# A change to a kernel

A Trainium2 kernel in raw Bass. Each change is traced through the code before it is run; then its result is given, and at the end why.

## The inputs

From the reference program:

~~~python
D_MODEL = 1024
BATCH = 1
SEQ = 512
DEPTH = 2
HEAD_DIM = 64
N_HEADS = D_MODEL // HEAD_DIM
HEADS_PER_MIXER = N_HEADS // 4
GROUP_W = HEADS_PER_MIXER * HEAD_DIM
D_MIX = 4 * GROUP_W
D_FF = 2816
Q_BLOCK = 128
ROPE_THETA = 10000.0
LN_EPS = 1e-5
NORM_EPS = 1e-6
NEG = -1e30
DIFF_QK_DIM = HEAD_DIM // 2
GDN_CONV = 4
GDN_CHUNK = 64
CMP_BLOCK = 32
CMP_STRIDE = 16
CMP_HIDDEN = 256
SLC_BLOCK = 64
SLC_TOPN = 16
WINDOW = 512
FORCE = 1e4
PROJ_SIZES = ((HEADS_PER_MIXER * DIFF_QK_DIM,) * 4 + (GROUP_W,)
              + (GROUP_W,) * 4 + (HEADS_PER_MIXER,) * 2
              + (GROUP_W,) + (HEAD_DIM,) * 6 + (3 * HEADS_PER_MIXER,)
              + (GROUP_W,) * 3)
P_TOTAL = sum(PROJ_SIZES)
kernel_name = 'hybrid_parallel_head_groups_block'
~~~

The reference program's inputs, by name, type and shape:

~~~text
x: float32 [1, 512, 1024]
w_in: float32 [2, 1024, 3220]
w_out: float32 [2, 1024, 1024]
ffn1_w_gu: float32 [2, 1024, 5632]
ffn1_w_down: float32 [2, 2816, 1024]
ffn2_w_gu: float32 [2, 1024, 5632]
ffn2_w_down: float32 [2, 2816, 1024]
ln1_g: float32 [2, 1024]
ln1_b: float32 [2, 1024]
ln2_g: float32 [2, 1024]
ln2_b: float32 [2, 1024]
ln3_g: float32 [2, 1024]
ln3_b: float32 [2, 1024]
diff_lam_q1: float32 [2, 32]
diff_lam_k1: float32 [2, 32]
diff_lam_q2: float32 [2, 32]
diff_lam_k2: float32 [2, 32]
diff_subln_g: float32 [2, 64]
gdn_conv_w: float32 [2, 4, 768]
gdn_a_log: float32 [2, 4]
gdn_dt_bias: float32 [2, 4]
gdn_norm_g: float32 [2, 64]
nsa_pe_k: float32 [2, 32, 64]
nsa_pe_v: float32 [2, 32, 64]
nsa_cmp_k_w1: float32 [2, 2048, 256]
nsa_cmp_k_w2: float32 [2, 256, 64]
nsa_cmp_v_w1: float32 [2, 2048, 256]
nsa_cmp_v_w2: float32 [2, 256, 64]
~~~

## The kernel

This version passes the check below. Parts that the changes do not touch are left out, as marked.

~~~python
import math
from contextlib import ExitStack
import numpy as np
import concourse.bass as bass
from concourse import mybir
F32 = mybir.dt.float32
F32R = mybir.dt.float32r
BF16 = mybir.dt.bfloat16
ALU = mybir.AluOpType
ACT = mybir.ActivationFunctionType
AX = mybir.AxisListType
P = 128
SEQ, DM, DEPTH, DFF = 512, 1024, 2, 2816
T = SEQ // P
KD = DM // P
FC = DFF // P
H, HD, DQK = 4, 64, 32
CH = 64
NCMP = 31
# ... lines 20 to 22 left out
C_GQ, C_GZ, C_GA, C_GB, C_NQ = 768, 1536, 1792, 1796, 1800
C_NKC, C_NVC, C_NVS, C_NVW, C_GATE = 2056, 2120, 2248, 2376, 2440
C_SQ, C_SK, C_SV, C_END = 2452, 2708, 2964, 3220
GDN_W = 3 * H * HD
HW = C_END - GDN_W
# ... lines 28 to 30 left out
PROJ_COLS = [768, 1152, C_GZ, C_GZ + 422, C_GZ + 844, C_GZ + 1264, C_END]
PROJ_LOADS = list(zip(PROJ_COLS, PROJ_COLS[1:])) + [(0, 384), (384, 768)]
RING = 2
SLOT = KD * 2 * GU_W
FFN_LOADS = GU_LOADS + len(DOWN_LOADS)
MIX_LOADS = len(PROJ_LOADS) + 4
# ... lines 37 to 45 left out
FIRST_LOAD = (0, FFN_LOADS, FFN_LOADS + MIX_LOADS)
# ... lines 47 to 50 left out
LEVELS = 6
PARAM_ROWS = 24 + 16 + 16
# ... lines 53 to 58 stand in the diff
        return [(u, "q"), (u, "k"), (u, "kh")]
    h, e = divmod(n - NSA_STEPS, 2 * T)
# ... lines 61 to 69 left out
def attends_after(n):
    s = turned_after(n)
    if s is not None and STEPS[s][1] == T - 1 and STEPS[s][0] % 2:
        return STEPS[s][0] // 2
# ... lines 74 to 84 stand in the diff
        if n < len(STEPS):
# ... lines 86 to 91 stand in the diff
        g = attends_after(n)
        if g is not None:
# ... lines 94 to 136 left out
    at, n = {}, 0
    for name, w in widths:
        at[name] = (n, n + w)
# ... lines 140 to 142 left out
def constants():
    at, n = const_columns()
# ... lines 145 to 157 left out
    blk = np.arange(32)[None, None, :]
# ... lines 159 to 161 left out
    def rope(dim, scale):
        inv = (np.float32(10000.0) ** (-np.arange(0, dim, 2, dtype=np.float32) / dim)).astype(np.float32)
        ang = tok.astype(np.float32) * inv[None, None, :]
        cos, sin = np.cos(ang) * scale, np.sin(ang) * scale
        return cos, np.stack([-sin, sin], 2)
    for pre, dim in (("", HD), ("d", DQK)):
        for kind, scale in (("q", np.float32(dim ** -0.5)), ("k", np.float32(1))):
            cos, sin = rope(dim, scale)
# ... lines 170 to 183 left out
    def __init__(self, sem, per_layer, start=0):
        self.sem, self.per_layer, self.start = sem, per_layer, start
    def at(self, layer, n):
        return self.sem, layer * self.per_layer + (n + self.start)
def trunk_program(nc, a, out):
    items = mixer_items()
    number = {key: n for n, (key, _) in enumerate(items)}
    drainer = {key: who for key, who in items}
    rank, seen = {}, {"act": 0, "dve": 0}
    for key, who in items:
# ... lines 194 to 196 left out
    with ctx:
# ... lines 198 to 202 left out
        def sb(name, shape, dt=F32):
# ... lines 204 to 208 left out
        def sem(name, per_layer, start=0):
# ... lines 210 to 217 left out
        scratch = place("scratch", xT_at, [2 * KD * SEQ], F32)
# ... lines 219 to 222 left out
        w2 = sb("w2", [P, 2, 2, HD])
        stage = sb("stage", [P, P])
        parT = sb("parT", [P, PARAM_ROWS])
# ... lines 226 to 232 left out
        def const(name):
            return consts[:, cat[name][0]:cat[name][1]]
# ... lines 235 to 237 left out
        ident, identb = const("ident"), mask("ident")
# ... lines 239 to 245 left out
        cmx = cols(16)
        gate = cols(T * 12)
# ... lines 248 to 270 left out
        outT = area("mix", off["gmix"], 4 * SEQ).rearrange("p (s t) -> p s t", s=4)
        area("nsaT", off["mix"], 6 * SEQ)
        h_tok = area("h", off["nsaT"], T * HW).rearrange("p (t c) -> p t c", t=T)
        pair0 = off["h"]
        pairT = area("pairT", pair0, 4 * SEQ).rearrange("p (s t) -> p s t", s=4)
        prob = area("prob", off["pairT"], 3 * SEQ).rearrange("p (s t) -> p s t", s=3)
        raw = arena[:, pair0:pair0 + 6 * 515].rearrange("p (j t) -> p j t", j=6)
        conv = area("conv", off["prob"], 6 * SEQ).rearrange("p (j t) -> p j t", j=6)
        siluz = area("siluz", off["conv"], T * 256).rearrange("p (t c) -> p t c", t=T)
# ... lines 280 to 284 left out
        def stacked(u, kind):
            n = {"q": 0, "k": 1, "kh": 2}[kind]
            if u < 2 * H:
                return nsa_r[:, u // 2, :] if n == 0 else nsa_r[:, 3 + n, :] if u % 2 == 0 else win_r[:, n - 1, :]
            if u < UNITS:
                h = (u - 2 * H) // 2
                if n == 2:
                    return (diff0_r, nsa_r[:, 4:6, :], win_r, nsa_r[:, 4:6, :])[h][:, u % 2, :]
                return (pair_r, nsa_r)[h % 2][:, 2 * (u % 2) + n, :]
            return (pair_r, nsa_r)[(u - UNITS) % 2][:, n, :]
        def stack_rows(u, kind):
# ... lines 296 to 309 stand in the diff
        attT = [arena[:, off["mix"] + 3 * SEQ:off["mix"] + 3 * SEQ + 1280], scratch[:, 2560:3840]]
        g0 = off["mix"]
# ... lines 312 to 332 left out
        X = scratch[:, 6144:8192].rearrange("p (t c) -> p t c", t=T)
# ... lines 334 to 343 left out
        proj_used = sem("proj_used", len(PROJ_LOADS))
# ... lines 345 to 347 left out
        bank_filled = sem("bank_filled", len(items))
# ... lines 349 to 357 left out
        drained_act = sem("drained_act", seen["act"])
        conv_silu = sem("conv_silu", 1)
        gates_exp = sem("gates_exp", 1)
        cmp_exp = sem("cmp_exp", 1)
# ... lines 362 to 372 left out
        drained_dve = sem("drained_dve", seen["dve"])
        conv_done = sem("conv_done", 6)
        gates_in = sem("gates_in", 1)
        nsa_rotated = sem("nsa_rotated", 1)
        blocks_ready = sem("blocks_ready", 2)
        cmp_shifted = sem("cmp_shifted", 1)
        cmp_probs = sem("cmp_probs", 1)
# ... lines 380 to 385 left out
        dup_ready = sem("dup_ready", 1)
# ... lines 387 to 392 left out
        waits_taken = sem("waits_taken", 0)
# ... lines 394 to 396 left out
        def filled(layer, key):
            return bank_filled.at(layer, number[key] + 1)
        def drained(layer, key):
            s = drained_act if drainer[key] == "act" else drained_dve
            return s.at(layer, rank[key])
# ... lines 402 to 404 left out
        def slot_at(n):
            return ring[:, n % RING, :]
        def load_arrived(layer, n):
            return slot_loaded[n % RING].at(layer, 32 * (n // RING + 1))
# ... lines 409 to 453 left out
        def _(sp):
# ... lines 455 to 481 left out
            def ffn_loads(l, w):
# ... lines 483 to 493 left out
                for idx, (f0, f1) in enumerate(DOWN_LOADS):
# ... lines 495 to 497 left out
                    src = a["down"][w][l].rearrange("(f p) c -> p f c", p=P)[:, f0:f1, :]
                    sp.dma_start(dst, src).then_inc(slot_loaded[n % RING].sem, 32)
            def mixer_loads(l):
                n = FIRST_LOAD[1]
                for c0, c1 in PROJ_LOADS:
                    wait_slot_free(l, n)
                    dst = ring[:, n % RING, 0:KD * (c1 - c0)].rearrange("p (k c) -> p k c", k=KD)
# ... lines 505 to 528 left out
        def _(pe):
            mm, tr = nc.tensor.matmul, nc.tensor.transpose
# ... lines 531 to 584 left out
            def mixer(l):
                pe.wait_ge(*turned_lo.at(l, 8))
                nxt = [0]
                def fill(*key, narrow=False):
                    q = number[key]
                    assert q == nxt[0], (key, items[nxt[0]])
                    nxt[0] += 1
                    if narrow:
                        pe.sem_inc(waits_taken.sem, 1)
                    if q >= 8:
                        pe.wait_ge(*drained(l, items[q - 8][0]))
                    if narrow:
                        pe.sem_inc(waits_taken.sem, 1)
                    return PS[:, q % 8, :]
                def done(ins):
                    ins.then_inc(bank_filled.sem, 1)
# ... lines 601 to 607 stand in the diff
                        pe.wait_ge(*unit_lo.at(l, FIRST_UNIT[1] + 2 * g + kh + 1))
                        hi, lo, _ = unit_views(1, 2 * g + kh)
                        wv = [e.rearrange("p (k c) -> p k c", k=4) for e in (hi, lo)]
                        for i, b in enumerate(banks_):
                            for k in range(4):
# ... lines 613 to 615 left out
                                else:
                                    ins = split_mm(b[:, 0:w], [e[:, s_] for e in x_], [e[:, k, :] for e in wv],
                                                   kh + k == 0, kh * k == 3)
                            if kh:
# ... lines 620 to 629 stand in the diff
                        hi = at + (w if kind != "q" else 0)
                        if kind == "kh":
                            ins = tr(b[0:w, s_], parts[:, i, hi:hi + w].bitcast(F32), ident)
# ... lines 633 to 636 left out
                for s in range(8):
# ... lines 638 to 690 stand in the diff
                        h, br = divmod(u - 2 * H, 2)
# ... lines 692 to 696 left out
                def scores(n):
                    u, i = STEPS[n]
                    w = (i + 1) * P
                    if n >= NSA_STEPS and i == 0:
                        pe.wait_ge(*drained(l, ("tr", u, "k")))
                        pe.sem_inc(waits_taken.sem, 1)
                        pe.wait_ge(*drained(l, ("tr", u, "kh")))
# ... lines 704 to 717 left out
                def attend(g):
# ... lines 719 to 733 left out
                    for i in range(T):
                        for k in range(i + 1):
# ... lines 736 to 741 stand in the diff
                        for u, kind in turns_after(n):
# ... lines 743 to 748 stand in the diff
                        attend(attends_after(n))
# ... lines 750 to 756 left out
                for m in range(H * T + 2):
                    if m < H * T:
                        h, j = m // T, T - 1 - m % T
                        if m % T == 0:
                            pe.wait_ge(*drained(l, ("tr", UNITS + h, "k")))
                            pe.wait_ge(*drained(l, ("tr", UNITS + h, "kh")))
# ... lines 763 to 828 left out
                for m in range(LEVELS * T + 1):
# ... lines 830 to 839 left out
                    if m - 1 >= T:
                        lev, i = divmod(m - 1, T)
                        t1 = T1[:, (m - 1) % 2, :]
# ... lines 843 to 929 left out
        def _(act):
            f_ = nc.scalar.activation
# ... lines 932 to 983 left out
            def ffn(l, w):
                s = 3 * w
                def gate(f, par):
                    act.wait_ge(*h_ready.at(l, w * FC - 1 + f))
                    act.wait_ge(*gu_ready.at(l, w * FC + 1 + f))
                    f_(sil[:, par, :], PS[:, par, :], ACT.Silu).then_inc(silu_ready.sem, 1)
# ... lines 990 to 1009 left out
            def mixer(l):
                steps[0] = 0
                def link(ins):
                    steps[0] += 1
                    ins.then_inc(act_done.sem, 1)
                    act.wait_ge(*act_done.at(l, steps[0]))
                def bank_of(*key):
                    act.wait_ge(*filled(l, key))
# ... lines 1018 to 1028 stand in the diff
                    ins.then_inc(tok_hi_ready.sem, 1)
                def drain_heads(dst, *key, **kw):
                    b = bank_of(*key)
                    f_(dst, b[0:dst.shape[0], 0:dst.shape[1]], ACT.Copy, **kw).then_inc(drained_act.sem, 1)
                act.wait_ge(*drained(l, ("par",)))
                for g in range(len(PROJ_LOADS)):
# ... lines 1035 to 1040 stand in the diff
                        b = bank_of("proj", m)
                        if g < 2:
                            nc.scalar.copy(raw[:, m, 3:515], b).then_inc(drained_act.sem, 1)
                        else:
                            c0, c1 = PROJ_LOADS[g]
# ... lines 1046 to 1056 stand in the diff
                link(f_(ab_ln, ab_e, ACT.Ln, bias=1.0))
                f_(ea, prm[:, 256:260], ACT.Exp)
                f_(lamexp, lamdot, ACT.Exp)
                cb, cg = C_GB - GDN_W, C_GATE - GDN_W
# ... lines 1061 to 1079 stand in the diff
                        b = bank_of("sc", n)
                        if n > NSA_STEPS and n % 2:
                            act.wait_ge(*probs_scaled.at(l, NSA_STEPS + (n - NSA_STEPS) // 2))
                        act.wait_ge(*row_max.at(l, n + 1))
                        f_(prob[:, n % 3, 0:w], b[:, 0:w], ACT.Exp, bias=nmax[:, n:n + 1],
                           accum_out=rsum[:, n:n + 1]).then_inc(drained_act.sem, 1)
                        if n == T:
                            split_tok_hi(2)
                        if n == NSA_STEPS + 2 * T * (H - 1):
                            split_tok_hi(3)
                        for u, kind in turns_after(n):
# ... lines 1091 to 1096 stand in the diff
                        nc.scalar.copy(probT[:, u % 2 if u < 2 * H else u // 2 % 2, 0:i + 1, i * P:(i + 1) * P],
                                       b[:, 0:(i + 1) * P].rearrange("p (n q) -> p n q", q=P)) \
                            .then_inc(drained_act.sem, 1)
                    g = attends_after(n)
                    if g is not None and g >= H:
                        b = bank_of("pv", g)
                        nc.scalar.copy(dmix[:, :, HD * (g - H):HD * (g - H + 1)],
                                       b[:, 0:256].rearrange("p (t c) -> p t c", t=T)).then_inc(drained_act.sem, 1)
                act.wait_ge(*norm_sum.at(l, 1))
                f_(rstd[:, 0:16], ssq[:, 0:16], ACT.Sqrt, bias=epses[:, 1:2], scale=1.0 / HD).then_inc(norm_std_ready.sem, 1)
                first = [0, 512, 896, 1152]
                act.preload_act_table_set("natural_log_exp_and_others")
                for m in range(H * T + 2):
                    if m < H * T:
# ... lines 1111 to 1118 left out
                        f_(t, t, ACT.Ln, bias=1.0).then_inc(soft_ln.sem, 1)
                        if m % T == 2 and h + 1 < H:
                            drain_heads(stacked(UNITS + h + 1, "q"), "tr", UNITS + h + 1, "q", scale=HD ** -0.5)
                            drain_heads(stacked(UNITS + h + 1, "kh")[0:HD, :], "tr", UNITS + h + 1, "kh")
                    if m >= 2:
# ... lines 1124 to 1126 left out
                        f_(attT[h % 2][:, first[j]:first[j] + w], b[:, 0:w], ACT.Exp).then_inc(drained_act.sem, 1)
                        if j == 0:
                            b = bank_of("sbo", h)
                            r = slice(HD * (h % 2), HD * (h % 2) + HD)
                            nc.scalar.copy(outT[r, 2 + h // 2, :], b[r, :]).then_inc(drained_act.sem, 1)
                for i in range(T):
                    b = bank_of("gtok", i, 0)
                    nc.scalar.copy(qtok[:, i, :], b[:, 0:256])
                    nc.scalar.copy(ktok[:, i, 0:128], b[:, 256:384]).then_inc(drained_act.sem, 1)
# ... lines 1136 to 1187 left out
        def _(dve):
            v = nc.vector
            tt, ts, stt = v.tensor_tensor, v.tensor_scalar, v.scalar_tensor_tensor
# ... lines 1191 to 1199 left out
            def link(l, ins):
                steps[0] += 1
                ins.then_inc(dve_done.sem, 1)
                dve.wait_ge(*dve_done.at(l, steps[0]))
# ... lines 1204 to 1268 left out
            def mixer(l):
                def bank_of(*key):
                    dve.wait_ge(*filled(l, key))
                    return bank(key)
                def drain(ins):
                    ins.then_inc(drained_dve.sem, 1)
                def tiles(x_):
                    return x_.rearrange("p (t c) -> p t c", t=T)
                def over(col, n):
                    return col.unsqueeze(2).broadcast_to([col.shape[0], col.shape[1], n])
                def head_scale(dst, src, colmn):
                    for i in range(T):
                        c = over(colmn[:, i * H:(i + 1) * H], HD)
                        ins = tt(dst[:, i, :].rearrange("p (h d) -> p h d", h=H),
                                 src[:, i, :].rearrange("p (h d) -> p h d", h=H), c, ALU.mult)
                    return ins
                b = bank_of("par")
# ... lines 1286 to 1292 stand in the diff
                    for m in proj_items(g):
                        if m % 2 == 0:
                            continue
                        b = bank_of("proj", m)
                        if g < 2:
                            drain(v.tensor_copy(raw[:, m, 3:515], b))
                        else:
                            c0, c1 = PROJ_LOADS[g]
                            d = c0 - (GDN_W if c0 >= C_GZ else 0)
                            drain(v.tensor_copy(h_tok[:, (m - 6) % 4, d:d + c1 - c0], b[:, 0:c1 - c0]))
                    for j in ([], [0, 1], [2, 3], [4, 5], [], [], [], [])[g]:
                        dve.wait_ge(*drained(l, ("proj", j)))
                        link(l, ts(conv[:, j, :], raw[:, j, 0:SEQ], parT[:, j:j + 1], None, ALU.mult))
                        for k in range(1, 4):
                            ins = stt(out=conv[:, j, :], in0=raw[:, j, k:k + SEQ], scalar=parT[:, 6 * k + j:6 * k + j + 1],
                                      in1=conv[:, j, :], op0=ALU.mult, op1=ALU.add)
# ... lines 1309 to 1314 stand in the diff
                link(l, tt(tiles(ab_x), h_tok[:, :, ca:ca + H],
                           prm[:, 260:264].unsqueeze(1).broadcast_to([P, T, H]), ALU.add))
                link(l, stt(out=ab_abs, in0=ab_x, scalar=-1.0, in1=ab_x, op0=ALU.mult, op1=ALU.max))
                lam = rinv[:, 0:1]
# ... lines 1319 to 1345 stand in the diff
                        ins = tt(lo, x_, hi.bitcast(F32), ALU.subtract)
# ... lines 1347 to 1353 stand in the diff
                dve.wait_ge(*gates_exp.at(l, 1))
                for s in (beta, gate):
                    link(l, ts(s, s, 1.0, None, ALU.add))
                    link(l, v.reciprocal(s, s))
                link(l, stt(out=ab_ln, in0=ab_x, scalar=0.0, in1=ab_ln, op0=ALU.max, op1=ALU.add))
                link(l, stt(out=tiles(gdec), in0=tiles(ab_ln), scalar=-1.0,
# ... lines 1360 to 1404 stand in the diff
                        return
                    p_ = prob[:, n % 3, 0:(i + 1) * P]
                    dve.wait_ge(*drained(l, ("sc", n)))
                    if n < NSA_STEPS:
                        g = gates[:, i, u // 2, 1 + u % 2:2 + u % 2]
                        link(l, v.reciprocal(rsum[:, n:n + 1], rsum[:, n:n + 1]))
                        ts(p_, p_, rsum[:, n:n + 1], g, ALU.mult, ALU.mult).then_inc(probs_scaled.sem, 1)
# ... lines 1412 to 1414 left out
                    stt(out=p_, in0=prob[:, (n - 1) % 3, 0:(i + 1) * P], scalar=rsum[:, n - 1:n], in1=p_,
                        op0=ALU.mult, op1=ALU.add).then_inc(probs_scaled.sem, 1)
                for n in range(len(STEPS) + 2):
                    if n < len(STEPS):
# ... lines 1419 to 1423 left out
                        if n == NSA_STEPS + 2 * T * (H - 1):
                            split_tok_lo(3)
# ... lines 1426 to 1431 stand in the diff
                        u, i = STEPS[n - 2]
                        b = bank_of("tp", n - 2)
                        drain(v.tensor_copy(probT[:, u % 2, 0:i + 1, i * P:(i + 1) * P],
                                            b[:, 0:(i + 1) * P].rearrange("p (n q) -> p n q", q=P)))
                    g = attends_after(n)
# ... lines 1437 to 1442 stand in the diff
                        ins = tt(tmp[:, i, :], src[:, i, :], src[:, i, :], ALU.mult)
                    link(l, ins)
# ... lines 1445 to 1464 left out
                for m in range(H * T):
# ... lines 1466 to 1469 left out
                    drain(stt(out=soft[:, h % 2, first[j]:first[j] + w], in0=b[:, 0:w], scalar=0.0,
# ... lines 1471 to 1473 left out
                    tt(d, d, const("sb01"), ALU.mult).then_inc(soft_ready.sem, 1)
                    if m % T == 2 and h + 1 < H:
                        drain_copy(stacked(UNITS + h + 1, "k"), "tr", UNITS + h + 1, "k")
# ... lines 1477 to 1481 left out
                drain(v.tensor_copy(gcol[0:64, 32:64], b[0:64, 32:64]))
# ... lines 1483 to 1522 left out
                for n in range(2 * T):
                    i, p = divmod(n, 2)
                    rows = slice(p * CH, (p + 1) * CH)
# ... lines 1526 to 1579 left out
            def link(l, ins):
                steps[0] += 1
                ins.then_inc(pool_done.sem, 1)
                pool.wait_ge(*pool_done.at(l, steps[0]))
# ... lines 1584 to 1669 left out
~~~

## The check

Each version is built for the chip and then run in the instruction-level simulator with its race detector on. The run must end, and the outputs must be finite and agree with the reference within bounds. A version can fail by a data race, a semaphore race, a deadlock, NaN or inf, wrong values, a read of memory that it has not written, or a refusal by the build. The simulator fills memory that was never written with NaN and refuses most reads of bytes that still belong to an earlier tile.

## Change 1, to the kernel above

~~~diff
--- before.py
+++ after.py
@@ -53,6 +53,8 @@
 NSA_STEPS = 2 * H * T
 STEPS = [(u, i) for u in range(2 * H) for i in range(T)] + \
         [(2 * H + 2 * h + br, i) for h in range(H) for i in range(T) for br in range(2)]
+COMPRESSED = {0: [("kcmp",), ("vcmp",)], 2: [("cs",)], 6: [("cpT", 0), ("cpT", 1)], 7: [("co", 0)],
+              8: [("cpT", 2), ("cpT", 3), ("co", 1)]}
 def turns_after(n):
     if n in (NSA_STEPS - 3, NSA_STEPS - 2):
         u = 2 * H + n - (NSA_STEPS - 3)
@@ -74,11 +76,11 @@
     return None
 def mixer_items():
     q = [(("par",), "dve")]
-    q += [(("proj", m), ("act", "dve")[m % 2]) for m in range(30)]
-    q += [(("trn", s), ("act", "dve")[s % 2]) for s in range(8)]
+    q += [(("proj", m), ("act", "dve")[m % 2]) for m in range(26)]
     q += [(("dup", s), "act") for s in range(2)]
-    q += [(("hid", s), "act") for s in range(2)] + [(("kcmp",), "dve"), (("vcmp",), "dve"), (("cs",), "dve")]
-    q += [(("cpT", h), ("act", "dve")[h % 2]) for h in range(H)] + [(("co", j), "dve") for j in range(2)]
+    q += [(("proj", m), ("act", "dve")[m % 2]) for m in range(26, 30)]
+    q += [(("hid", s), "act") for s in range(2)]
+    q += [(("trn", s), ("act", "dve")[s % 2]) for s in range(8)] + [(("hidT",), "act")]
     def turn(u, kind):
         q.append((("tr", u, kind), {"q": "act", "k": "dve", "kh": "act"}[kind]))
     for n in range(len(STEPS) + 2):
@@ -86,6 +88,7 @@
             q.append((("sc", n), "act"))
             for u, kind in turns_after(n):
                 turn(u, kind)
+            q += [(key, "act" if key in (("cpT", 0), ("cpT", 2)) else "dve") for key in COMPRESSED.get(n, [])]
         if turned_after(n) is not None:
             s = n - 2
             q.append((("tp", s), "dve" if s < NSA_STEPS and STEPS[s][1] == 2 else "act"))
@@ -296,14 +299,15 @@
             w = DQK if 2 * H <= u < UNITS else HD
             return w if kind == "kh" else 2 * w
         parts = place("parts", xT_at + 4096, [T, 1024], F32R)
-        dupT = scratch[:, 0:1024].rearrange("p (s t) -> p s t", s=2)
-        blk = scratch[:, 1024:1024 + 992].rearrange("p (s j c) -> p s j c", s=2, j=16)
-        cpTs = scratch[:, 2048:4096].rearrange("p (t c) -> p t c", t=T)
-        csb = prob[:, 0, :].rearrange("p (n c) -> p n c", c=32)
+        dup = pairT[:, 0:2, :].rearrange("p s (t c) -> p s t c", c=P)
+        dupT = prob[:, 0:2, :]
+        blk = siluz.rearrange("p t c -> p (t c)")[:, 0:992].rearrange("p (s j c) -> p s j c", s=2, j=16)
+        hid_tok = pairT[:, 2, :].rearrange("p (s c) -> p s c", s=2)
         hid = pairT[:, 3, 0:128].rearrange("p (s f c) -> p s f c", s=2, f=2)
         kcmpT = pairT[:, 3, 128:160]
         vcmp = pairT[:, 3, 160:224]
-        dup = pairT[:, 0:2, :].rearrange("p s (t c) -> p s t c", c=P)
+        csb = pairT[:, 2, :].rearrange("p (n c) -> p n c", c=32)
+        cpTs = pairT[:, 0:2, :]
         probT = scratch[:, 0:4096].rearrange("p (b k q) -> p b k q", b=2, k=T)
         tmpl = scratch[:, 2816:2816 + 1024].rearrange("p (t c) -> p t c", t=T)
         soft = scratch[:, 0:2560].rearrange("p (b n) -> p b n", b=2)
@@ -601,7 +605,16 @@
                 pe.wait_ge(*params_loaded.at(l, 16 * PARAM_DMAS))
                 b = fill("par", narrow=True)
                 done(tr(b[:, 0:PARAM_ROWS], stage[0:PARAM_ROWS, :], ident[0:PARAM_ROWS, 0:PARAM_ROWS]))
+                def turn_heads(b, src, width):
+                    for i in range(T):
+                        ins = tr(b[0:width, i * P:(i + 1) * P], src(i), ident)
+                    return ins
                 for g in range(len(PROJ_LOADS)):
+                    if g == len(PROJ_LOADS) - 1:
+                        pe.wait_ge(*dup_ready.at(l, 1))
+                        for s in range(2):
+                            b = fill("dup", s)
+                            done(turn_heads(b, lambda i: dup[:, s, i, :], P))
                     w = PROJ_LOADS[g][1] - PROJ_LOADS[g][0]
                     banks_ = [fill("proj", m) for m in proj_items(g)]
                     for kh in range(2):
@@ -620,10 +633,15 @@
                                 done(ins)
                         if not kh:
                             ins.then_inc(proj_used.sem, 1)
-                def turn_heads(b, src, width):
-                    for i in range(T):
-                        ins = tr(b[0:width, i * P:(i + 1) * P], src(i), ident)
-                    return ins
+                for s in range(2):
+                    n = FIRST_LOAD[1] + len(PROJ_LOADS) + s
+                    pe.wait_ge(*load_arrived(l, n))
+                    pe.wait_ge(*blocks_ready.at(l, s + 1))
+                    b = fill("hid", s, narrow=True)
+                    wv = slot_at(n).rearrange("p (k c) -> p k c", k=16)
+                    for k in range(16):
+                        ins = mm(b[0:NCMP, 0:256], lhsT=blk[:, s, k, :], rhs=wv[:, k, :], start=k == 0, stop=k == 15)
+                    done(ins)
                 def turn_parts(b, at, w, kind):
                     for i in range(T):
                         s_ = slice(i * P, (i + 1) * P)
@@ -638,53 +656,47 @@
                     b = fill("trn", s, narrow=True)
                     done(turn_parts(b, 2 * HD * s if s < 4 else 512 + 2 * HD * ((s - 4) // 2), HD,
                                     "q" if s < 4 else ("k", "kh")[s % 2]))
-                pe.wait_ge(*dup_ready.at(l, 1))
+                pe.wait_ge(*drained(l, ("hid", 1)))
+                b = fill("hidT", narrow=True)
                 for s in range(2):
-                    b = fill("dup", s)
-                    done(turn_heads(b, lambda i: dup[:, s, i, :], P))
-                for s in range(2):
-                    n = FIRST_LOAD[1] + len(PROJ_LOADS) + s
-                    pe.wait_ge(*load_arrived(l, n))
-                    pe.wait_ge(*blocks_ready.at(l, s + 1))
-                    b = fill("hid", s)
-                    wv = slot_at(n).rearrange("p (k c) -> p k c", k=16)
                     for f in range(2):
-                        for k in range(16):
-                            ins = mm(b[:, f * 32:f * 32 + NCMP], lhsT=wv[:, k, f * P:(f + 1) * P],
-                                     rhs=blk[:, s, k, :], start=k == 0, stop=k == 15)
-                    done(ins)
-                pe.wait_ge(*drained(l, ("hid", 1)))
-                b = fill("kcmp", narrow=True)
-                for f in range(2):
-                    for e in range(2):
-                        ins = mm(b[HD * e:HD * e + HD, 0:NCMP], lhsT=w2[:, 0, f, :], rhs=hid[:, 0, f, 0:NCMP],
-                                 start=f == 0, stop=f == 1)
+                        c = (2 * s + f) * 32
+                        ins = tr(b[:, c:c + NCMP], hid_tok[0:NCMP, s, f * P:(f + 1) * P], ident[0:NCMP, 0:NCMP])
                 done(ins)
-                b = fill("vcmp", narrow=True)
-                for f in range(2):
-                    ins = mm(b[0:NCMP, 0:HD], lhsT=hid[:, 1, f, 0:NCMP], rhs=w2[:, 1, f, :], start=f == 0, stop=f == 1)
-                done(ins)
-                pe.wait_ge(*drained(l, ("kcmp",)))
-                b = fill("cs")
-                for i in range(T):
-                    for h in range(H):
-                        c = (i * H + h) * 32
-                        ins = mm(b[:, c:c + NCMP], lhsT=stacked(2 * h, "q")[:, i * P:(i + 1) * P].bitcast(F32),
-                                 rhs=kcmpT[:, 0:NCMP], start=True, stop=True)
-                done(ins)
-                pe.wait_ge(*cmp_probs.at(l, 1))
-                for h in range(H):
-                    b = fill("cpT", h, narrow=True)
-                    for i in range(T):
-                        ins = tr(b[0:NCMP, i * P:(i + 1) * P], csb[:, i * H + h, 0:NCMP], ident)
-                    done(ins)
-                for j in range(2):
-                    pe.wait_ge(*drained(l, ("cpT", 2 * j)))
-                    pe.wait_ge(*drained(l, ("cpT", 2 * j + 1)))
-                    b = fill("co", j, narrow=True)
-                    for e in range(2):
-                        ins = mm(b[HD * e:HD * (e + 1), :], lhsT=vcmp[0:NCMP, :], rhs=cpTs[0:NCMP, 2 * j + e, :],
-                                 start=True, stop=True)
+                def compressed(name, j=0):
+                    if name == "kcmp":
+                        pe.wait_ge(*drained(l, ("hidT",)))
+                        b = fill("kcmp", narrow=True)
+                        for f in range(2):
+                            for e in range(2):
+                                ins = mm(b[HD * e:HD * e + HD, 0:NCMP], lhsT=w2[:, 0, f, :],
+                                         rhs=hid[:, 0, f, 0:NCMP], start=f == 0, stop=f == 1)
+                    elif name == "vcmp":
+                        b = fill("vcmp", narrow=True)
+                        for f in range(2):
+                            ins = mm(b[0:NCMP, 0:HD], lhsT=hid[:, 1, f, 0:NCMP], rhs=w2[:, 1, f, :],
+                                     start=f == 0, stop=f == 1)
+                    elif name == "cs":
+                        pe.wait_ge(*drained(l, ("kcmp",)))
+                        b = fill("cs", narrow=True)
+                        for n in range(T * H):
+                            i, h = divmod(n, H)
+                            ins = mm(b[:, n * 32:n * 32 + NCMP],
+                                     lhsT=stacked(2 * h, "q")[:, i * P:(i + 1) * P].bitcast(F32),
+                                     rhs=kcmpT[:, 0:NCMP], start=True, stop=True)
+                    elif name == "cpT":
+                        pe.wait_ge(*cmp_probs.at(l, 1))
+                        b = fill("cpT", j, narrow=True)
+                        for i in range(T):
+                            ins = tr(b[0:NCMP, i * P:(i + 1) * P], csb[:, i * H + j, 0:NCMP], ident)
+                    else:
+                        pe.wait_ge(*drained(l, ("cpT", 2 * j)))
+                        pe.sem_inc(waits_taken.sem, 1)
+                        pe.wait_ge(*drained(l, ("cpT", 2 * j + 1)))
+                        b = fill("co", j, narrow=True)
+                        for e in range(2):
+                            ins = mm(b[HD * e:HD * (e + 1), :], lhsT=vcmp[0:NCMP, :], rhs=cpTs[0:NCMP, e, :],
+                                     start=True, stop=True)
                     done(ins)
                 def turn(u, kind):
                     if u < UNITS:
@@ -736,6 +748,9 @@
                             ins = mm(b[:, i * HD:(i + 1) * HD], lhsT=probT[:, h % 2, k, i * P:(i + 1) * P],
                                      rhs=h_tok[:, k, c:c + HD], start=k == 0, stop=k == i)
                     done(ins)
+                pe.wait_ge(*drained(l, ("trn", 6)))
+                pe.wait_ge(*drained(l, ("trn", 7)))
+                pe.sem_inc(waits_taken.sem, 1)
                 for n in range(len(STEPS) + 2):
                     if n < len(STEPS):
                         scores(n)
@@ -743,6 +758,8 @@
                             if kind == "q" and (u == 2 * H or u == UNITS):
                                 pe.wait_ge(*tok_lo_ready.at(l, 2 if u < UNITS else 3))
                             turn(u, kind)
+                        for key in COMPRESSED.get(n, []):
+                            compressed(*key)
                     if turned_after(n) is not None:
                         turn_probs(n - 2)
                     if attends_after(n) is not None:
@@ -1018,11 +1035,11 @@
                     return bank(key)
                 def split_tok_hi(n):
                     if n == 1:
-                        act.wait_ge(*nsa_rotated.at(l, 1))
+                        act.wait_ge(*filled(l, ("proj", 29)))
                     elif n == 2:
                         act.wait_ge(*diff_rotated.at(l, 1))
                         act.wait_ge(*filled(l, ("trn", 7)))
-                    else:
+                    elif n == 3:
                         act.wait_ge(*filled(l, ("tr", UNITS - 1, "k")))
                     for hi, _, x_ in token_parts(n):
                         ins = nc.scalar.copy(hi, x_)
@@ -1035,6 +1052,13 @@
                     if g + 1 < len(PROJ_LOADS):
                         split_hi(l, 1, 2 * g + 2)
                         split_hi(l, 1, 2 * g + 3)
+                    if g == 5:
+                        act.wait_ge(*conv_done.at(l, 6))
+                        f_(conv[:, :, :], conv[:, :, :], ACT.Silu).then_inc(conv_silu.sem, 1)
+                    if g == 7:
+                        act.wait_ge(*nsa_rotated.at(l, 1))
+                        for s in range(2):
+                            drain_heads(dupT[:, s, :], "dup", s)
                     for m in proj_items(g):
                         if m % 2:
                             continue
@@ -1046,11 +1070,18 @@
                             d = c0 - (GDN_W if c0 >= C_GZ else 0)
                             nc.scalar.copy(h_tok[:, (m - 6) % 4, d:d + c1 - c0], b[:, 0:c1 - c0]) \
                                 .then_inc(drained_act.sem, 1)
-                act.wait_ge(*conv_done.at(l, 6))
-                f_(conv[:, :, :], conv[:, :, :], ACT.Silu).then_inc(conv_silu.sem, 1)
+                split_tok_hi(1)
+                for s in range(2):
+                    b = bank_of("hid", s)
+                    f_(hid_tok[0:NCMP, s, :], b[0:NCMP, 0:256], ACT.Silu).then_inc(drained_act.sem, 1)
                 act.wait_ge(*gates_in.at(l, 1))
                 z = C_GZ - GDN_W
                 link(f_(siluz[:, :, :], h_tok[:, :, z:z + 256], ACT.Silu))
+                for s in range(0, 8, 2):
+                    drain_heads(stacked(2 * s, "q") if s < 4 else stacked(s // 2 - 2, "k"), "trn", s)
+                b = bank_of("hidT")
+                nc.scalar.copy(hid[:, :, :, 0:NCMP], b[:, 0:128].rearrange("p (s f c) -> p s f c", s=2, f=2)[:, :, :, 0:NCMP]) \
+                    .then_inc(drained_act.sem, 1)
                 act.sem_inc(waits_taken.sem, 1)
                 act.preload_act_table_set("natural_log_exp_and_others")
                 link(f_(ab_e, ab_abs, ACT.Exp, scale=-1.0))
@@ -1061,19 +1092,6 @@
                 f_(beta.rearrange("p (t h) -> p t h", t=T), h_tok[:, :, cb:cb + H], ACT.Exp, scale=-1.0)
                 f_(gate.rearrange("p (t h) -> p t h", t=T), h_tok[:, :, cg:cg + 12], ACT.Exp,
                    scale=-1.0).then_inc(gates_exp.sem, 1)
-                split_tok_hi(1)
-                for s in range(0, 8, 2):
-                    drain_heads(stacked(2 * s, "q") if s < 4 else stacked(s // 2 - 2, "k"), "trn", s)
-                for s in range(2):
-                    drain_heads(dupT[:, s, :], "dup", s)
-                for s in range(2):
-                    b = bank_of("hid", s)
-                    f_(hid[:, s, :, 0:NCMP], b[:, 0:64].rearrange("p (f c) -> p f c", f=2)[:, :, 0:NCMP],
-                       ACT.Silu).then_inc(drained_act.sem, 1)
-                act.wait_ge(*cmp_shifted.at(l, 1))
-                f_(csb[:, :, 0:NCMP], csb[:, :, 0:NCMP], ACT.Exp).then_inc(cmp_exp.sem, 1)
-                for h in (0, 2):
-                    drain_heads(cpTs[0:NCMP, h, :], "cpT", h)
                 for n in range(len(STEPS) + 2):
                     if n < len(STEPS):
                         w = (STEPS[n][1] + 1) * P
@@ -1091,6 +1109,12 @@
                             if kind != "k":
                                 drain_heads(stacked(u, kind)[0:stack_rows(u, kind), :], "tr", u, kind,
                                             **(dict(scale=HD ** -0.5) if u == UNITS and kind == "q" else {}))
+                        if n == 3:
+                            act.wait_ge(*cmp_shifted.at(l, 1))
+                            f_(csb[:, :, 0:NCMP], csb[:, :, 0:NCMP], ACT.Exp).then_inc(cmp_exp.sem, 1)
+                        for key in COMPRESSED.get(n, []):
+                            if drainer[key] == "act":
+                                drain_heads(cpTs[0:NCMP, 0, :], *key)
                     if turned_after(n) is not None and drainer[("tp", n - 2)] == "act":
                         u, i = STEPS[n - 2]
                         b = bank_of("tp", n - 2)
@@ -1286,7 +1310,36 @@
                 v.memset(raw[:, :, 0:3], 0.0)
                 drain(v.tensor_copy(parT[:, :], b[:, 0:PARAM_ROWS]))
                 dve.wait_ge(*drained(l, ("par",)))
+                def rotate(part, n, c):
+                    for i in range(T):
+                        src = h_tok[:, i, c:c + (256 if part == "q" else 384)].rearrange("p (n w) -> p n w", n=n)
+                        src = src[:, :, 0:HD].rearrange("p n (a d) -> p n a d", a=2)
+                        cos = const("c" + part)[:, i * 32:(i + 1) * 32].unsqueeze(1).unsqueeze(1)
+                        sin = const("s" + part)[:, i * 64:(i + 1) * 64].rearrange("p (a d) -> p a d", a=2).unsqueeze(1)
+                        t0 = prob[:, 0, 0:64 * n].rearrange("p (n a d) -> p n a d", n=n, a=2)
+                        t1 = prob[:, 1, 0:64 * n].rearrange("p (n a d) -> p n a d", n=n, a=2)
+                        tt(t0, src, cos.broadcast_to([P, n, 2, 32]), ALU.mult)
+                        link(l, tt(t1, src[:, :, ::-1, :], sin.broadcast_to([P, n, 2, 32]), ALU.mult))
+                        ins = tt(src, t0, t1, ALU.add)
+                        if part == "q" and i == T - 1:
+                            ins.then_inc(nsa_rotated.sem, 1)
+                        else:
+                            link(l, ins)
+                def compression_blocks():
+                    for s in range(2):
+                        dve.wait_ge(*drained(l, ("dup", s)))
+                        for r in range(2):
+                            rows = slice(HD * r, HD * (r + 1))
+                            src = dupT[rows, s, :].rearrange("p (c q) -> p q c", q=16)
+                            for e in range(2):
+                                pe_ = over(parT[rows, 24 + 16 * s + 8 * e:24 + 16 * s + 8 * e + 8], NCMP)
+                                ins = tt(blk[rows, s, 8 * e:8 * e + 8, :], src[:, r::2, e:e + NCMP], pe_, ALU.add)
+                                if r == 0 or e == 0:
+                                    link(l, ins)
+                        ins.then_inc(blocks_ready.sem, 1)
                 for g in range(len(PROJ_LOADS)):
+                    if g == 7:
+                        compression_blocks()
                     if g + 1 < len(PROJ_LOADS):
                         split_lo(l, 1, 2 * g + 2)
                         split_lo(l, 1, 2 * g + 3)
@@ -1309,6 +1362,15 @@
                             if k < 3:
                                 link(l, ins)
                         ins.then_inc(conv_done.sem, 1)
+                    if g == 5:
+                        dve.wait_ge(*drained(l, ("proj", 16)))
+                        dve.wait_ge(*drained(l, ("proj", 17)))
+                        rotate("k", 3, C_NKC - GDN_W)
+                        for s, c in ((0, C_NKC - GDN_W), (1, C_NVC - GDN_W)):
+                            ins = v.tensor_copy(dup[:, s].rearrange("p t (a d) -> p t a d", a=2),
+                                                h_tok[:, :, c:c + HD].unsqueeze(2).broadcast_to([P, T, 2, HD]))
+                        ins.then_inc(dup_ready.sem, 1)
+                        rotate("q", 4, C_NQ - GDN_W)
                 dve.wait_ge(*drained(l, ("proj", 28)))
                 dve.wait_ge(*drained(l, ("proj", 29)))
                 ca = C_GA - GDN_W
@@ -1319,27 +1381,6 @@
                 prod = prob[:, 2, 0:64]
                 link(l, tt(prod, prm[:, 0:64], prm[:, 64:128], ALU.mult))
                 v.tensor_reduce(lamdot, prod.rearrange("p (a d) -> p a d", a=2), AX.X, ALU.add).then_inc(gates_in.sem, 1)
-                for i in range(T):
-                    cq, ck = C_NQ - GDN_W, C_NKC - GDN_W
-                    for src, kind, n in ((h_tok[:, i, cq:cq + 256].rearrange("p (n a d) -> p n a d", n=4, a=2), "q", 4),
-                                         (h_tok[:, i, ck:ck + 384].rearrange("p (n w) -> p n w", n=3)[:, :, 0:HD]
-                                          .rearrange("p n (a d) -> p n a d", a=2), "k", 3)):
-                        cos = const("c" + kind)[:, i * 32:(i + 1) * 32].unsqueeze(1).unsqueeze(1)
-                        sin = const("s" + kind)[:, i * 64:(i + 1) * 64].rearrange("p (a d) -> p a d", a=2).unsqueeze(1)
-                        t0 = prob[:, 0, 0:64 * n].rearrange("p (n a d) -> p n a d", n=n, a=2)
-                        t1 = prob[:, 1, 0:64 * n].rearrange("p (n a d) -> p n a d", n=n, a=2)
-                        tt(t0, src, cos.broadcast_to([P, n, 2, 32]), ALU.mult)
-                        link(l, tt(t1, src[:, :, ::-1, :], sin.broadcast_to([P, n, 2, 32]), ALU.mult))
-                        ins = tt(src, t0, t1, ALU.add)
-                        if i == T - 1 and kind == "k":
-                            ins.then_inc(nsa_rotated.sem, 1)
-                        else:
-                            link(l, ins)
-                dve.wait_ge(*nsa_rotated.at(l, 1))
-                for s, c in ((0, C_NKC - GDN_W), (1, C_NVC - GDN_W)):
-                    ins = v.tensor_copy(dup[:, s].rearrange("p t (a d) -> p t a d", a=2),
-                                        h_tok[:, :, c:c + HD].unsqueeze(2).broadcast_to([P, T, 2, HD]))
-                ins.then_inc(dup_ready.sem, 1)
                 def split_tok_lo(n):
                     dve.wait_ge(*tok_hi_ready.at(l, n))
                     for hi, lo, x_ in token_parts(n):
@@ -1347,7 +1388,7 @@
                     ins.then_inc(tok_lo_ready.sem, 1)
                 def drain_copy(dst, *key):
                     b = bank_of(*key)
-                    drain(v.tensor_copy(dst, b[0:dst.shape[0], :]))
+                    drain(v.tensor_copy(dst, b[0:dst.shape[0], 0:dst.shape[1]]))
                 split_tok_lo(1)
                 for s in range(1, 8, 2):
                     drain_copy(stacked(2 * s, "q") if s < 4 else stacked(s // 2 - 2, "kh")[0:HD, :], "trn", s)
@@ -1360,45 +1401,37 @@
                             in1=ea.unsqueeze(1).broadcast_to([P, T, H]), op0=ALU.mult, op1=ALU.mult))
                 link(l, tt(lam, lamexp[:, 1:2], lamexp[:, 0:1], ALU.subtract))
                 tt(neglam, lam, prm[:, 264:265], ALU.subtract).then_inc(gates_ready.sem, 1)
-                for s in range(2):
-                    dve.wait_ge(*drained(l, ("dup", s)))
-                    for r in range(2):
-                        rows = slice(HD * r, HD * (r + 1))
-                        src = dupT[rows, s, :].rearrange("p (c q) -> p q c", q=16)
-                        for e in range(2):
-                            pe_ = over(parT[rows, 24 + 16 * s + 8 * e:24 + 16 * s + 8 * e + 8], NCMP)
-                            ins = tt(blk[rows, s, 8 * e:8 * e + 8, :], src[:, r::2, e:e + NCMP], pe_, ALU.add)
-                            if r == 0 or e == 0:
-                                link(l, ins)
-                    ins.then_inc(blocks_ready.sem, 1)
-                b = bank_of("kcmp")
-                drain(v.tensor_copy(kcmpT[:, 0:NCMP], b[:, 0:NCMP]))
-                b = bank_of("vcmp")
-                drain(v.tensor_copy(vcmp[0:NCMP, :], b[0:NCMP, 0:HD]))
-                b = bank_of("cs")
+                gates = tiles(gate).rearrange("p t (h b) -> p t h b", b=3)
                 cn = csb[:, :, 0:NCMP]
                 def by_tile(x_):
                     return x_.rearrange("p (t h) c -> p t h c", t=T)
                 def tile_mask(name):
                     return tiles(const(name)).unsqueeze(2).broadcast_to([P, T, H, 32])[:, :, :, 0:NCMP]
-                drain(tt(by_tile(cn), by_tile(b.rearrange("p (n c) -> p n c", c=32)[:, :, 0:NCMP]),
-                         tile_mask("cneg"), ALU.add))
-                dve.wait_ge(*drained(l, ("cs",)))
-                link(l, v.tensor_reduce(cmx, cn, AX.X, ALU.max))
-                tt(cn, cn, over(cmx, NCMP), ALU.subtract).then_inc(cmp_shifted.sem, 1)
-                dve.wait_ge(*cmp_exp.at(l, 1))
-                link(l, v.tensor_reduce(cmx, cn, AX.X, ALU.add))
-                link(l, v.reciprocal(cmx, cmx))
-                link(l, tt(cn, cn, over(cmx, NCMP), ALU.mult))
-                link(l, tt(by_tile(cn), by_tile(cn), tile_mask("c01"), ALU.mult))
-                gates = tiles(gate).rearrange("p t (h b) -> p t h b", b=3)
-                tt(by_tile(cn), by_tile(cn), gates[:, :, :, 0].unsqueeze(3).broadcast_to([P, T, H, NCMP]),
-                   ALU.mult).then_inc(cmp_probs.sem, 1)
-                for h in (1, 3):
-                    drain_copy(cpTs[0:NCMP, h, :], "cpT", h)
-                for j in range(2):
-                    drain_copy(outT[:, j, :], "co", j)
-                dve.wait_ge(*drained(l, ("co", 1)))
+                def compressed(name, j=0):
+                    if name == "kcmp":
+                        drain_copy(kcmpT[:, 0:NCMP], "kcmp")
+                    elif name == "vcmp":
+                        drain_copy(vcmp[0:NCMP, :], "vcmp")
+                    elif name == "cs":
+                        b = bank_of("cs")
+                        drain(tt(by_tile(cn), by_tile(b.rearrange("p (n c) -> p n c", c=32)[:, :, 0:NCMP]),
+                                 tile_mask("cneg"), ALU.add))
+                        dve.wait_ge(*drained(l, ("cs",)))
+                        link(l, v.tensor_reduce(cmx, cn, AX.X, ALU.max))
+                        tt(cn, cn, over(cmx, NCMP), ALU.subtract).then_inc(cmp_shifted.sem, 1)
+                    elif name == "cpT":
+                        if drainer[("cpT", j)] == "dve":
+                            drain_copy(cpTs[0:NCMP, 1, :], "cpT", j)
+                    else:
+                        drain_copy(outT[:, j, :], "co", j)
+                def compressed_probs():
+                    dve.wait_ge(*cmp_exp.at(l, 1))
+                    link(l, v.tensor_reduce(cmx, cn, AX.X, ALU.add))
+                    link(l, v.reciprocal(cmx, cmx))
+                    link(l, tt(cn, cn, over(cmx, NCMP), ALU.mult))
+                    link(l, tt(by_tile(cn), by_tile(cn), tile_mask("c01"), ALU.mult))
+                    tt(by_tile(cn), by_tile(cn), gates[:, :, :, 0].unsqueeze(3).broadcast_to([P, T, H, NCMP]),
+                       ALU.mult).then_inc(cmp_probs.sem, 1)
                 def scale_probs(n):
                     u, i = STEPS[n]
                     if n >= NSA_STEPS and u % 2 == 0:
@@ -1426,6 +1459,10 @@
                         for u, kind in turns_after(n):
                             if kind == "k":
                                 drain_copy(stacked(u, kind)[0:stack_rows(u, kind), :], "tr", u, kind)
+                        if n == 4:
+                            compressed_probs()
+                        for key in COMPRESSED.get(n, []):
+                            compressed(*key)
                     if 1 <= n <= len(STEPS):
                         scale_probs(n - 1)
                     if turned_after(n) is not None and drainer[("tp", n - 2)] == "dve":
@@ -1437,6 +1474,8 @@
                     if g is not None and g < H:
                         b = bank_of("pv", g)
                         r = slice(HD * (g % 2), HD * (g % 2) + HD)
+                        if g == 0:
+                            dve.wait_ge(*drained(l, ("co", 1)))
                         drain(tt(outT[r, g // 2, :], outT[r, g // 2, :], b[r, :], ALU.add))
                 def sums_of_squares(dst, src, tmp, last):
                     for i in range(T):
~~~

### Trace

1. The hunks, in order.
 - `COMPRESSED`: new table of compressed-branch items for score steps 0, 2, 6, 7, 8.
 - `mixer_items`: `dup` moves between proj 25 and 26; `hid` precedes `trn`; `hidT` is new; `kcmp`…`co` go inside the step loop. From proj 26 on, many bank numbers `q % 8` and drain ranks shift.
 - Views: `dupT` to `prob[:, 0:2]`, `blk` to `siluz`, `hid_tok` and `csb` to `pairT[2]`, `cpTs` to `pairT[0:2]`.
 - PE: `dup` at g = 7, swapped `hid` operands, `hidT`, `compressed()`, waits on trn 6 and 7.
 - ACT: conv Silu at g = 5, dup drains at g = 7, `split_tok_hi(1)` on proj 29, hid and hidT drains, csb Exp at n = 3, cpT drains.
 - DVE: `rotate`, `compression_blocks`, `compressed`, `compressed_probs` at n = 4, a co 1 wait before pv 0.

2. Projection groups. `PROJ_LOADS` has 8 entries: g 0,1 give m 0..5, then g = 2..7 give four each, up to 29. g = 7 is m 26..29, which matches `range(26)` before `dup`. NSA columns 1800..2440 lie in g = 2,3,4 (1536..2800), m ≤ 17. `rotate` waits for 16 (ACT, covers lower even m) and 17 (DVE, covers odd m). The rotation reads written data.

3. Drain ranks against program order. ACT queue: …24, dup 0, dup 1, 26, 28, hid 0, hid 1, trn 0,2,4,6, hidT. ACT code: dup before the m loop at g = 7, then hid, siluz, trn, hidT. Equal. DVE: 25, 27, 29, trn 1,3,5,7, then kcmp, vcmp at n = 0. Equal. Within a step the item order is sc, turns, compressed, tp; ACT and DVE code follow it. n = 8 gives cpT 2 (ACT), cpT 3 and co 1 (DVE), as in the list.

4. Does g = 7 deadlock? PE waits `dup_ready`, made by DVE at g = 5 after proj 16 and 17. dup 0 is item 27 and needs item 19; proj 26..29 are items 29..32 and need items 21..24, proj 20..23, drained by g = 5 and 6. ACT waits `nsa_rotated`, also from DVE g = 5. DVE g = 7 waits for dup drains from ACT. DVE g = 5 needs ACT g = 4, PE's g = 5 fills and split units. ACT g = 5 waits `conv_done` 6, produced at DVE g = 3. No cycle.

5. Overlap with `raw`. `raw` covers pair0+0..3090, so pairT (0..2048) and prob from 2048. DVE writes prob and dup at g = 5, after its own last reads of raw at g = 3. The last `stt` posts `conv_done`, which DVE does not await; this is a write after a read on one engine, and DVE's wait at g = 5 for its own later drain of proj 17 (g = 4) covers the read. ACT's writes to raw were awaited through `drained(("proj", j))`. ACT writes pairT[2], [3] and prob after `conv_done` and `nsa_rotated`. Closed.

6. dup and dupT. `rotate("k")` ends with `link`, so the dup copy reads completed k. dup's PE reads finish before cpTs overwrites it at n = 6. dupT shares prob with t0,t1; the last q add reads them and then posts `nsa_rotated`, which ACT awaits. The first Exp into prob[0] awaits `row_max` 1, issued and posted after DVE's dupT reads. Closed.

7. blk in siluz. blk needs 2·16·31 = 992 of 1024 columns. ACT writes siluz only after both `bank_of("hid", s)`; PE matmuls complete in order, so blk reads are done. conv ends at 3584+3072 = 6656, before siluz. Whether weight-unit storage shares siluz is in omitted lines.

8. hid shapes. `lhsT=blk[:, s, k, :]` is [128,31], rhs [128,256], output [31,256] in one bank, K = 128. hidT transposes [31,128] to [128,31] with a 31×31 identity at columns 0, 32, 64, 96. The ACT copy takes 31 of each 32. The Trainium skill says a starting matmul clears bits and not data, so neighbouring finished columns survive. The load wait and `blocks_ready` stand before the matmuls. w2 is unchanged.

9. `split_tok_hi(1)` writes parts over xT. It now waits for proj 29 filled, so PE has finished reading xT. Rotated h_tok was already ordered by ACT's `nsa_rotated` wait at g = 7. DVE's lo split follows `tok_hi_ready`. Closed.

10. Steps n = 0..2. Relative items: trn 0..7 = 0..7, hidT 8, sc0 9, kcmp 10, vcmp 11, sc1 12, sc2 13, cs 14, tp0 15. cs needs trn 6 drained; kcmp needs trn 2. PE explicitly waits trn 6 and 7 before scores(0), replacing the ordering of the removed block. DVE drains kcmp at n = 0; cs at n = 2 waits it. csb overwrites hid_tok only after cs is filled, later than hidT's transposes. No cycle.

11. Softmax. DVE n = 2 posts `cmp_shifted`; ACT n = 3 Exp posts `cmp_exp`; DVE n = 4 normalises with links and posts `cmp_probs`; PE waits it at n = 6. ACT n = 3 needs `row_max` 4 from DVE n = 3, before DVE blocks at n = 4. gate was computed with links earlier. At n = 4 ACT needs row_max 5. Its exact place against `compressed_probs` does not matter, since `cmp_exp` comes from ACT n = 3.

12. cpTs with two slots. co 0 at n = 7 reads slots 0,1. cpT 2 and 3 rewrite them at n = 8. Could a rewrite pass co 0? Both drains wait `bank_filled` for cpT 2 and 3, which are counted after co 0. Bank reuse: …sc6, cpT0, cpT1, tp4, sc7, co0, tp5, sc8, cpT2, cpT3, co1; co1 reuses cpT1's bank, drained before co 0. vcmp is a DVE drain before cpT 1, so co reads it completed.

13. outT. pv 0 falls at n = 9 (step 7 is u = 1, i = 3), after co 0 at 7 and co 1 at 8, with the added wait. Diff stacks enter pairT only around n = 29, long after vcmp and csb are dead.

14. Table sets. hid Silu and siluz precede `preload_act_table_set`; after it come Exp, Ln and copies. Narrowed `drain_copy` gives 31 columns for kcmpT and 64 for vcmp; the others stay whole.

15. Earlier `nsa_rotated` and `conv_silu` could matter to the Pool program, whose waits are left out. The item total grows by one, and the bank use after the mixer is also left out. No printed line turns either into a fault.

16. Weighing. No certain fault was found. The riskiest new access is the rewrite of cpTs at n = 8, closed by the ordered `bank_filled` wait in `drain_heads`/`drain_copy`; next is blk inside siluz, closed by `bank_of("hid", s)`. The residual risk is a race in unseen Pool or unit-storage lines. The forecast is a pass.

Verdict before the run: it passes the check (chance of passing: 77 in 100).

### Result

The version passed the check.

## Why change 1 passed

A near version failed with a data race:

~~~text
RaceCondition: Single-core race (core 0)
WRITE(nsa_r_76) without proper synchronization with prior op READ(nsa_r_76) which is PE instruction #2446, but this WRITE is only synchronized with PE instructions through #2429.
Prior Instruction I-2290 :  PE Matmult wait:S[drained_dve]>=R[PE_tmp_2287] out=[dt.float32@banks_set+2048:[[4096, 128], [1, 128]]] in=[dt.float32r@nsa_r_76_set+2048:[[3072, 128], [1, 128]], dt.float32r@nsa_r_76_set:[[3072, 128], [1, 128]]] start_tensor_calc=True stop_tensor_calc=False tile_size=(128, 128) tile_position=(0, 0) 
[cut]
~~~

From that version to this one:

~~~diff
--- before.py
+++ after.py
@@ -749,4 +749,7 @@
                                      rhs=h_tok[:, k, c:c + HD], start=k == 0, stop=k == i)
                     done(ins)
+                pe.wait_ge(*drained(l, ("trn", 6)))
+                pe.wait_ge(*drained(l, ("trn", 7)))
+                pe.sem_inc(waits_taken.sem, 1)
                 for n in range(len(STEPS) + 2):
                     if n < len(STEPS):
~~~

The tightest place is the first score step. `scores(0)` reads `nsa_r` slots 0, 4 and 5, which the `trn` drains write. The old block between them made PE wait for `drained(("hid", 1))` and `drained(("kcmp",))`, each later in its drainer's order than the `trn` drains. The change moves `hid` ahead of `trn` and `kcmp` after `scores(0)`, so both covers go. Bank reuse gives little: `sc 0` stands nine items after `trn 0`, so it waits only for `trn 1`, which fits the message's wait on `drained_dve`. The bank wait of `hidT` reaches only `trn 0`.

The added waits on `("trn", 6)` and `("trn", 7)` close this. The counters rise in drain order, so they cover all eight.

The near version lacks those lines. Its message names a PE read of `nsa_r` at +2048 and +0, 128 wide, which fits the K and Q of step 0. The write knows PE only through #2429. At one transpose per tile (the branch that `trn 6` takes is not printed), twelve transposes of `trn 5` to `trn 7`, four of `hidT` and the first score matmul make 17, and 2429 + 17 = 2446. The write is therefore likely ACT's drain of `trn 4` into slot 4; the message does not name it. The rule, that a read needs a wait covering the write of its operand, comes from code and message.

The trace in hindsight. The forecast was right. Step 10 decided it: it quotes the PE wait for trn 6 and 7 before `scores(0)` and says it replaces the ordering of the removed block. It did not work out that the bank wait of `sc 0` reaches only `trn 1`, and step 16 ranked the `cpTs` rewrite as riskiest, while the near run failed at the `nsa_r` operands.

The recounted numbers hold, among them items 27 and 29 to 32, the 6656 end of `conv`, and `co 1` reusing the bank of `cpT 1`.

Steps 7 and 15 left doubts on omitted lines (unit storage, Pool waits, later banks). The pass settles them for the simulator only; on the chip they are not run.

To carry over. When work is reordered across a block that is removed, list which earlier drains its waits covered, then check that the first reader still has a wait reaching each of them; the bank-reuse wait here reached only an item eight places back.
